# A change to a kernel

A Trainium2 kernel in Tile. Each change is traced through the code before it is run; then its result is given, and at the end why.

## The inputs

From the reference program:

~~~python
D_MODEL = 1024
BATCH = 1
SEQ = 1024
DEPTH = 2
N_A = DEPTH // 2
N_B = DEPTH - N_A
N_HEADS = 16
HEAD_DIM = D_MODEL // N_HEADS
CONV_W = 31
FFN_DIM = 2816
FFN_CONV_W = 3
PLE_DIM = 256
Q_BLOCK = 128
LN_EPS = 1e-5
DN_ALPHA = (2.0 * DEPTH) ** 0.25
DN_BETA = (8.0 * DEPTH) ** -0.25
kernel_name = "yoco_conformer_stickbreaking_hybrid"
_drawn_inputs = setup_inputs
def setup_inputs(seed: int = 0) -> dict:
    key = jax.random.key(seed)
    ks = jax.random.split(key, 32)
    D, F = D_MODEL, FFN_DIM
    def nrm(k, shape, scale):
        return jax.random.normal(k, shape, jnp.float32) * scale
    return {
        "x": nrm(ks[0], (BATCH, SEQ, D), 1.0),
        "p": nrm(ks[1], (DEPTH, BATCH, SEQ, PLE_DIM), 1.0),
        "a_pw1_w": nrm(ks[2], (N_A, D, 2 * D), D ** -0.5),
        "a_pw1_b": nrm(ks[3], (N_A, 2 * D), 0.02),
        "a_dw_w": nrm(ks[4], (N_A, CONV_W, D), CONV_W ** -0.5),
        "a_dw_b": nrm(ks[5], (N_A, D), 0.02),
        "a_ln_g": 1.0 + nrm(ks[6], (N_A, D), 0.02),
        "a_ln_b": nrm(ks[7], (N_A, D), 0.02),
        "a_pw2_w": nrm(ks[8], (N_A, D, D), D ** -0.5 * DN_BETA),
        "a_pw2_b": nrm(ks[9], (N_A, D), 0.02),
        "b_wq": nrm(ks[10], (N_B, D, D), D ** -0.5),
        "kv_wk": nrm(ks[11], (D, D), D ** -0.5),
        "kv_wv": nrm(ks[12], (D, D), D ** -0.5 * DN_BETA),
        "b_wo": nrm(ks[13], (N_B, D, D), D ** -0.5 * DN_BETA),
        "ln_mix_g": 1.0 + nrm(ks[14], (DEPTH, D), 0.02),
        "ln_mix_b": nrm(ks[15], (DEPTH, D), 0.02),
        "ffn_w_up": nrm(ks[16], (DEPTH, D, F), D ** -0.5),
        "ffn_w_gate": nrm(ks[17], (DEPTH, D, F), D ** -0.5),
        "ffn_conv_w": nrm(ks[18], (DEPTH, FFN_CONV_W, F), FFN_CONV_W ** -0.5),
        "ffn_conv_b": nrm(ks[19], (DEPTH, F), 0.02),
        "ffn_w_down": nrm(ks[20], (DEPTH, F, D), F ** -0.5 * DN_BETA),
        "ple_w_gate": nrm(ks[21], (DEPTH, D, D), D ** -0.5),
        "ple_w_proj": nrm(ks[22], (DEPTH, PLE_DIM, D), PLE_DIM ** -0.5 * DN_BETA),
        "ln_ffn_g": 1.0 + nrm(ks[23], (DEPTH, D), 0.02),
        "ln_ffn_b": nrm(ks[24], (DEPTH, D), 0.02),
    }
def setup_inputs(seed=0):
    import zlib
    import numpy as np
    out = dict(_drawn_inputs(seed))
    spreads = {}
    factors = {'a_pw1_b': 8.0,
     'a_dw_b': 6.757,
     'a_ln_g': 62.629,
     'a_ln_b': 66.828,
     'a_pw2_b': 23.549,
     'ffn_conv_b': 8.0}
    for name, (base, spread) in spreads.items():
        noise = np.random.default_rng([zlib.crc32(name.encode()), seed]).standard_normal(out[name].shape)
        drawn = base * np.exp(spread * noise) if base else spread * noise
        out[name] = __import__('jax').numpy.asarray(drawn.astype(out[name].dtype))
    for name, factor in factors.items():
        out[name] = (out[name] * factor).astype(out[name].dtype)
    return out
~~~

## The kernel

This version passes the check below.

~~~python
from contextlib import ExitStack
import concourse.bass as bass
import concourse.tile as tile
from concourse import mybir
from concourse._compat import with_exitstack
from concourse.masks import make_identity
F32 = mybir.dt.float32
F32R = mybir.dt.float32r
I32 = mybir.dt.int32
BF16 = mybir.dt.bfloat16
AF = mybir.ActivationFunctionType
ALU = mybir.AluOpType
PSUM = bass.MemoryType.PSUM
DRAM = bass.MemoryType.DRAM
P = 128
D = 1024
S = 1024
KT = 8
HALF = 512
H = 16
DH = 64
CONV_W = 31
PAD = CONV_W - 1
F = 2816
FT = F // P
PLE = 256
EPS = 1e-5
ALPHA = (2.0 * 2) ** 0.25
NEG = -1.0e30
@with_exitstack
def trunk_kernel(ctx: ExitStack, tc, x, p, a_pw1_w, a_pw1_b, a_dw_w, a_dw_b, a_ln_g, a_ln_b, a_pw2_w, a_pw2_b,
                 b_wq, kv_wk, kv_wv, b_wo, ln_mix_g, ln_mix_b, ffn_w_up, ffn_w_gate, ffn_conv_w, ffn_conv_b,
                 ffn_w_down, ple_w_gate, ple_w_proj, ln_ffn_g, ln_ffn_b, out, stop=None):
    nc = tc.nc
    x2d = x[0]
    out2d = out[0]
    def pool(name, bufs=1, stack=ctx, **kw):
        return stack.enter_context(tc.tile_pool(name=name, bufs=bufs, reuse_waits="tile", **kw))
    const = pool("const")
    xtp = pool("xtp", 4)
    rawp = pool("rawp", 3)
    dram = pool("dram", 1, space=DRAM)
    def sub_l(eng, l, full, h):
        eng.tensor_tensor(out=l, in0=full, in1=h.bitcast(F32), op=ALU.subtract)
    def f32v(ap):
        return ap.bitcast(F32)
    ident = const.tile([P, P], F32, name="ident")
    make_identity(nc, ident)
    identb = const.tile([P, P], BF16, name="identb")
    nc.vector.tensor_copy(out=identb, in_=ident)
    maskb = const.tile([P, P], BF16, name="maskb")
    nc.gpsimd.memset(maskb, 0.0)
    nc.gpsimd.affine_select(out=maskb, in_=maskb, pattern=[[-1, P]], compare_op=ALU.is_gt, fill=NEG,
                            base=0, channel_multiplier=1)
    zero = const.tile([P, 1], F32, name="zero")
    nc.gpsimd.memset(zero, 0.0)
    vec_a = const.tile([P, P], F32, name="vec_a")
    vec_b = const.tile([P, 88], F32, name="vec_b")
    dwc = const.tile([P, KT, CONV_W], F32, name="dwc")
    def w_slab(src, kts, cols):
        return src.rearrange("(k p) n -> p k n", p=P)[:, kts, cols]
    class Weights:
        def __init__(self, wp):
            self.wp = wp
        def load(self, src, shape):
            a, b = shape
            n = a * b
            raw = rawp.tile([P, 1024], F32, name="raw")
            rv = raw[:, 0:n].rearrange("p (a b) -> p a b", a=a)
            nc.sync.dma_start(out=rv, in_=src)
            h = self.wp.tile([P, 1024], F32R, name="wh")
            l = self.wp.tile([P, 1024], F32R, name="wl")
            nc.scalar.copy(out=h[:, 0:n], in_=raw[:, 0:n])
            sub_l(nc.gpsimd, l[:, 0:n], raw[:, 0:n], h[:, 0:n])
            return (h[:, 0:n].rearrange("p (a b) -> p a b", a=a),
                    l[:, 0:n].rearrange("p (a b) -> p a b", a=a))
    def mm3(o, sh, sl, mh, ml, first, last):
        nc.tensor.matmul(out=o, lhsT=sh, rhs=mh, start=first, stop=False)
        nc.tensor.matmul(out=o, lhsT=sh, rhs=ml, start=False, stop=False)
        nc.tensor.matmul(out=o, lhsT=sl, rhs=mh, start=False, stop=last)
    def new_xT():
        return [[xtp.tile([P, KT, HALF], F32R, name="xT") for _ in range(2)] for _ in range(2)]
    def to_T(psp, src, xT, t):
        half, tt = divmod(t, 4)
        ps = psp.tile([P, 1024], F32, name="big")
        for k in range(KT):
            nc.tensor.transpose(out=ps[:, k * P:(k + 1) * P], in_=src[:, k * P:(k + 1) * P], identity=ident)
        pv = ps.rearrange("p (k t) -> p k t", k=KT)
        h, l = (xT[half][i][:, :, tt * P:(tt + 1) * P] for i in range(2))
        nc.scalar.copy(out=h, in_=pv)
        sub_l(nc.vector, l, pv, h)
    def bcast(pl, vec):
        t = pl.tile([P, 1024], F32, name="gb")
        nc.sync.dma_start(out=t, in_=vec.rearrange("(o n) -> o n", o=1).broadcast_to([P, 1024]))
        return t
    def ln_stats(pl, src):
        st = pl.tile([P, 2, 6], F32, name="st")
        for i in range(2):
            nc.vector.bn_stats(out=st[:, i, :], in_=src[:, i * HALF:(i + 1) * HALF])
        mv = pl.tile([P, 2], F32, name="mv")
        nc.vector.bn_aggr(out=mv, in_=st)
        ve = pl.tile([P, 1], F32, name="ve")
        nc.vector.tensor_scalar(out=ve, in0=mv[:, 1:2], scalar1=EPS, scalar2=None, op0=ALU.add)
        rstd = pl.tile([P, 1], F32, name="rstd")
        tmp = pl.tile([P, 1], F32, name="nt")
        nc.vector.tensor_scalar(out=tmp.bitcast(I32), in0=ve.bitcast(I32), scalar1=1, scalar2=None,
                                op0=ALU.logical_shift_right)
        nc.vector.tensor_scalar(out=rstd.bitcast(I32), in0=tmp.bitcast(I32), scalar1=-1.0, scalar2=float(0x5f3759df),
                                op0=ALU.mult, op1=ALU.add)
        for _ in range(3):
            nc.vector.scalar_tensor_tensor(out=tmp, in0=rstd, scalar=ve, in1=rstd, op0=ALU.mult, op1=ALU.mult)
            nc.vector.tensor_scalar(out=tmp, in0=tmp, scalar1=-0.5, scalar2=1.5, op0=ALU.mult, op1=ALU.add)
            nc.vector.tensor_tensor(out=rstd, in0=rstd, in1=tmp, op=ALU.mult)
        return mv, rstd
    def layer_norm(pl, src, dst, g, b):
        mv, rstd = ln_stats(pl, src)
        nc.vector.scalar_tensor_tensor(out=dst, in0=src, scalar=mv[:, 0:1], in1=g, op0=ALU.subtract, op1=ALU.mult)
        nc.vector.scalar_tensor_tensor(out=dst, in0=dst, scalar=rstd, in1=b, op0=ALU.mult, op1=ALU.add)
    def ffn_phase(i, xT, res, g, b, sb, wts, psp, finish):
        small = sb
        bias = vec_a if i == 0 else vec_b
        off = 40 if i == 0 else 0
        def cw(f, j):
            return bias[:, off + j * FT + f:off + j * FT + f + 1]
        def cb(f):
            return bias[:, off + 66 + f:off + 66 + f + 1]
        pT = [[sb.tile([P, S], F32R, name=nm, bufs=4) for _ in range(2)] for nm in ("hid_h", "hid_l")]
        for t2 in range(4):
            raw = rawp.tile([P, 1024], F32, name="raw")
            rv = raw[:, 0:512].rearrange("p (t e) -> p t e", t=2)
            nc.sync.dma_start(out=rv, in_=p[i, 0, t2 * 256:(t2 + 1) * 256, :].rearrange("(t p) e -> p t e", p=P))
            ps = psp.tile([P, HALF], F32, name="sm")
            for j in range(2):
                for t in range(2):
                    nc.tensor.transpose(out=ps[:, j * 256 + t * P:j * 256 + (t + 1) * P],
                                        in_=rv[:, t, j * P:(j + 1) * P], identity=ident)
            for j in range(2):
                h, l = (pT[q][j][:, t2 * 256:(t2 + 1) * 256] for q in range(2))
                nc.scalar.copy(out=h, in_=ps[:, j * 256:(j + 1) * 256])
                sub_l(nc.vector, l, ps[:, j * 256:(j + 1) * 256], h)
        def ple_tile(q, t, wg, wj):
            half, tt = divmod(t, 4)
            ts = slice(tt * P, (tt + 1) * P)
            ps = psp.tile([P, HALF], F32, name="sm")
            xh, xl = xT[half]
            for k in range(KT):
                wh, wl = wg[k // 4]
                mm3(ps[:, 0:256], xh[:, k, ts], xl[:, k, ts], wh[:, k % 4, :], wl[:, k % 4, :], k == 0, k == KT - 1)
            wh, wl = wj
            for k in range(2):
                mm3(ps[:, 256:512], pT[0][k][:, t * P:(t + 1) * P], pT[1][k][:, t * P:(t + 1) * P],
                    wh[:, k, :], wl[:, k, :], k == 0, k == 1)
            sg = sb.tile([P, 256], F32, name="sg", bufs=2)
            nc.scalar.activation(out=sg, in_=ps[:, 0:256], func=AF.Sigmoid)
            nc.vector.tensor_tensor(out=sg, in0=ps[:, 256:512], in1=sg, op=ALU.mult)
            rv = res[t][:, q * 256:(q + 1) * 256]
            nc.vector.scalar_tensor_tensor(out=rv, in0=rv, scalar=ALPHA, in1=sg, op0=ALU.mult, op1=ALU.add)
        for halves, qs in (((0, 1), (0, 1)), ((1, 0), (2, 3))):
            ws = {}
            for half in halves:
                for q in qs:
                    if q not in ws:
                        cs = slice(q * 256, (q + 1) * 256)
                        wg = [wts.load(w_slab(ple_w_gate[i], slice(kk * 4, kk * 4 + 4), cs), (4, 256))
                              for kk in range(2)]
                        ws[q] = (wg, wts.load(w_slab(ple_w_proj[i], slice(0, 2), cs), (2, 256)))
                    for t in range(half * 4, half * 4 + 4):
                        ple_tile(q, t, *ws[q])
        def up(f):
            cs = slice(f * P, (f + 1) * P)
            pss = []
            for w in (ffn_w_gate, ffn_w_up):
                wh, wl = wts.load(w_slab(w[i], slice(0, KT), cs), (KT, P))
                ps = psp.tile([P, 1024], F32, name="big")
                for half in range(2):
                    xh, xl = xT[half]
                    for k in range(KT):
                        mm3(ps[:, half * HALF:(half + 1) * HALF], wh[:, k, :], wl[:, k, :], xh[:, k, :], xl[:, k, :],
                            k == 0, k == KT - 1)
                pss.append(ps)
            pg, pu = pss
            acc = sb.tile([P, S], F32, name="acc", bufs=2)
            nc.scalar.activation(out=acc, in_=pg, func=AF.Identity, bias=cb(f), scale=cw(f, 2))
            for sh, j in ((1, 1), (2, 0)):
                nc.vector.scalar_tensor_tensor(out=acc[:, sh:], in0=pg[:, 0:S - sh], scalar=cw(f, j), in1=acc[:, sh:],
                                               op0=ALU.mult, op1=ALU.add)
            nc.scalar.activation(out=acc, in_=acc, func=AF.Silu)
            nc.vector.tensor_tensor(out=acc, in0=acc, in1=pu, op=ALU.mult)
            h = sb.tile([P, S], F32R, name="hid_h", bufs=4)
            l = sb.tile([P, S], F32R, name="hid_l", bufs=4)
            nc.scalar.copy(out=h, in_=acc)
            sub_l(nc.vector, l, acc, h)
            return h, l
        def down_w(f):
            return wts.load(ffn_w_down[i][f * P:(f + 1) * P, :].rearrange("p (a n) -> p a n", a=1), (1, 1024))
        def down(hids, dws, halves):
            n = len(hids)
            for half in halves:
                for t in range(half * 4, half * 4 + 4):
                    ts = slice(t * P, (t + 1) * P)
                    for c in range(2):
                        cs = slice(c * HALF, (c + 1) * HALF)
                        ps = psp.tile([P, HALF], F32, name="sm")
                        for j, ((h, l), (wh, wl)) in enumerate(zip(hids, dws)):
                            mm3(ps, h[:, ts], l[:, ts], wh[:, 0, cs], wl[:, 0, cs], j == 0, j == n - 1)
                        rv = res[t][:, cs]
                        nc.vector.tensor_tensor(out=rv, in0=rv, in1=ps, op=ALU.add)
        groups = [(2 * j, 2 * j + 1) for j in range(FT // 2)]
        pend = []
        for j, (f0, f1) in enumerate(groups):
            hids = [up(f0), up(f1)]
            if pend:
                down(*pend.pop(), (0, 1))
            pend.append((hids, [down_w(f0), down_w(f1)]))
        down(*pend.pop(), (0, 1))
        for t in range(8):
            layer_norm(small, res[t], res[t], g, b)
            finish(t)
    class Both:
        def __init__(self, big, sm):
            self.big, self.sm = big, sm
        def tile(self, shape, dt, name):
            return (self.big if name == "big" else self.sm).tile(shape, dt, name=name)
    with ExitStack() as l0:
        wts = Weights(pool("wp", 6, l0))
        resp = pool("resp", 8, l0)
        xT = new_xT()
        x1T = [None, None]
        hb = []
        res = []
        with ExitStack() as ph:
            sb = pool("cv", 1, ph)
            ps_c = pool("ps_c", 2, ph, space=PSUM)
            stage = sb.tile([P, P], F32, name="stage", bufs=2)
            nc.sync.dma_start(out=stage[0:16], in_=a_pw1_b[0].rearrange("(k p) -> k p", p=P))
            nc.sync.dma_start(out=stage[16:24], in_=a_dw_b[0].rearrange("(k p) -> k p", p=P))
            nc.sync.dma_start(out=stage[24:32], in_=a_ln_g[0].rearrange("(k p) -> k p", p=P))
            nc.sync.dma_start(out=stage[32:40], in_=a_ln_b[0].rearrange("(k p) -> k p", p=P))
            nc.sync.dma_start(out=stage[40:106], in_=ffn_conv_w[0].rearrange("w (k p) -> (w k) p", p=P))
            nc.sync.dma_start(out=stage[106:128], in_=ffn_conv_b[0].rearrange("(k p) -> k p", p=P))
            ps = ps_c.tile([P, HALF], F32, name="sm")
            nc.tensor.transpose(out=ps[:, 0:P], in_=stage, identity=ident)
            nc.vector.tensor_copy(out=vec_a, in_=ps[:, 0:P])
            stage = sb.tile([P, P], F32, name="stage", bufs=2)
            nc.sync.dma_start(out=stage[0:66], in_=ffn_conv_w[1].rearrange("w (k p) -> (w k) p", p=P))
            nc.sync.dma_start(out=stage[66:88], in_=ffn_conv_b[1].rearrange("(k p) -> k p", p=P))
            ps = ps_c.tile([P, HALF], F32, name="sm")
            nc.tensor.transpose(out=ps[:, 0:88], in_=stage[0:88], identity=ident[0:88, 0:88])
            nc.vector.tensor_copy(out=vec_b, in_=ps[:, 0:88])
            for q in range(2):
                stage = sb.tile([P, P], F32, name="stage", bufs=2)
                for c in range(4):
                    nc.sync.dma_start(out=stage[c * CONV_W:(c + 1) * CONV_W],
                                      in_=a_dw_w[0][:, (q * 4 + c) * P:(q * 4 + c + 1) * P])
                ps = ps_c.tile([P, HALF], F32, name="sm")
                n = 4 * CONV_W
                nc.tensor.transpose(out=ps[:, 0:n], in_=stage[0:n], identity=ident[0:n, 0:n])
                nc.vector.tensor_copy(out=dwc[:, q * 4:(q + 1) * 4, :],
                                      in_=ps[:, 0:n].rearrange("p (c w) -> p c w", c=4))
            for t in range(8):
                raw = rawp.tile([P, 1024], F32, name="raw")
                nc.sync.dma_start(out=raw, in_=x2d[t * P:(t + 1) * P, :])
                to_T(ps_c, raw, xT, t)
            for c in range(KT):
                wa = wts.load(w_slab(a_pw1_w[0], slice(0, KT), slice(c * P, (c + 1) * P)), (KT, P))
                wg = wts.load(w_slab(a_pw1_w[0], slice(0, KT), slice(D + c * P, D + (c + 1) * P)), (KT, P))
                hbt = resp.tile([P, PAD + S], F32, name="res")
                hb.append(hbt)
                nc.gpsimd.memset(hbt[:, 0:PAD], 0.0)
                for half in range(2):
                    xh, xl = xT[half]
                    ps = ps_c.tile([P, 1024], F32, name="big")
                    for o, (wh, wl) in ((HALF, wg), (0, wa)):
                        for k in range(KT):
                            mm3(ps[:, o:o + HALF], wh[:, k, :], wl[:, k, :], xh[:, k, :], xl[:, k, :], k == 0, k == KT - 1)
                    hs = hbt[:, PAD + half * HALF:PAD + (half + 1) * HALF]
                    nc.scalar.activation(out=hs, in_=ps[:, HALF:], func=AF.Sigmoid, bias=vec_a[:, 8 + c:9 + c])
                    nc.vector.scalar_tensor_tensor(out=hs, in0=ps[:, 0:HALF], scalar=vec_a[:, c:c + 1], in1=hs,
                                                   op0=ALU.add, op1=ALU.mult)
            gbp = pool("gbc", 3, ph)
            b2, g1, b1 = bcast(gbp, a_pw2_b[0]), bcast(gbp, ln_mix_g[0]), bcast(gbp, ln_mix_b[0])
            def depthwise(half):
                ys = []
                for c in range(KT):
                    y = sb.tile([P, HALF], F32, name="y", bufs=8)
                    o = half * HALF
                    nc.vector.tensor_scalar(out=y, in0=hb[c][:, o:o + HALF], scalar1=dwc[:, c, 0:1],
                                            scalar2=vec_a[:, 16 + c:17 + c], op0=ALU.mult, op1=ALU.add)
                    for j in range(1, CONV_W):
                        nc.vector.scalar_tensor_tensor(out=y, in0=hb[c][:, o + j:o + j + HALF], scalar=dwc[:, c, j:j + 1],
                                                       in1=y, op0=ALU.mult, op1=ALU.add)
                    ys.append(y)
                return ys
            def conv_ln(half, ys):
                yns = []
                for tt in range(4):
                    ps = ps_c.tile([P, 1024], F32, name="big")
                    for c in range(KT):
                        nc.tensor.transpose(out=ps[:, c * P:(c + 1) * P], in_=ys[c][:, tt * P:(tt + 1) * P],
                                            identity=ident)
                    mv, rstd = ln_stats(sb, ps)
                    nb = sb.tile([P, 1], F32, name="nb")
                    nc.vector.scalar_tensor_tensor(out=nb, in0=mv[:, 0:1], scalar=-1.0, in1=rstd, op0=ALU.mult,
                                                   op1=ALU.mult)
                    yn = sb.tile([P, 1024], F32, name="yn", bufs=4)
                    nc.scalar.activation(out=yn, in_=ps, func=AF.Identity, bias=nb, scale=rstd)
                    yns.append(yn)
                hh = xtp.tile([P, KT, HALF], F32R, name="xT")
                hl = xtp.tile([P, KT, HALF], F32R, name="xT")
                for c in range(KT):
                    ps = ps_c.tile([P, HALF], F32, name="sm")
                    for tt in range(4):
                        nc.tensor.transpose(out=ps[:, tt * P:(tt + 1) * P], in_=yns[tt][:, c * P:(c + 1) * P],
                                            identity=ident)
                    sl = sb.tile([P, HALF], F32, name="sl", bufs=2)
                    nc.scalar.activation(out=sl, in_=ps, func=AF.Silu, bias=vec_a[:, 32 + c:33 + c],
                                         scale=vec_a[:, 24 + c:25 + c])
                    nc.scalar.copy(out=hh[:, c, :], in_=sl)
                    sub_l(nc.gpsimd, hl[:, c, :], sl, hh[:, c, :])
                return hh, hl
            def pw2(half, hh, hl):
                ts4 = range(half * 4, half * 4 + 4)
                for t in ts4:
                    r = resp.tile([P, PAD + S], F32, name="res")[:, 0:1024]
                    nc.sync.dma_start(out=r, in_=x2d[t * P:(t + 1) * P, :])
                    nc.vector.scalar_tensor_tensor(out=r, in0=r, scalar=ALPHA, in1=b2, op0=ALU.mult, op1=ALU.add)
                    res.append(r)
                for cc in range(4):
                    cs = slice(cc * 256, (cc + 1) * 256)
                    ws = [wts.load(w_slab(a_pw2_w[0], slice(kk * 4, kk * 4 + 4), cs), (4, 256)) for kk in range(2)]
                    for t in ts4:
                        tl = slice((t % 4) * P, (t % 4 + 1) * P)
                        ps = ps_c.tile([P, HALF], F32, name="sm")
                        for k in range(KT):
                            wh, wl = ws[k // 4]
                            mm3(ps[:, 0:256], hh[:, k, tl], hl[:, k, tl], wh[:, k % 4, :], wl[:, k % 4, :],
                                k == 0, k == KT - 1)
                        rv = res[t][:, cs]
                        nc.vector.tensor_tensor(out=rv, in0=rv, in1=ps[:, 0:256], op=ALU.add)
                for t in ts4:
                    layer_norm(sb, res[t], res[t], g1, b1)
                x1T[half] = [xtp.tile([P, KT, HALF], F32R, name="xT") for _ in range(2)]
                for t in ts4:
                    to_T(ps_c, res[t], x1T, t)
            for half in range(2):
                ys = depthwise(half)
                hh, hl = conv_ln(half, ys)
                pw2(half, hh, hl)
        if stop == "x1":
            for t in range(8):
                nc.sync.dma_start(out=out2d[t * P:(t + 1) * P, :], in_=res[t])
            return
        x2d_dram = dram.tile([S, D], F32, name="x2_dram")
        with ExitStack() as ph:
            sb = pool("f0", 1, ph)
            ps_big = pool("ps_f0", 2, ph, space=PSUM)
            ps_sm = pool("ps_f0s", 4, ph, space=PSUM)
            psp = Both(ps_big, ps_sm)
            gbp = pool("gbf", 2, ph)
            g2, b2 = bcast(gbp, ln_ffn_g[0]), bcast(gbp, ln_ffn_b[0])
            x2T = [None, None]
            def finish(t):
                nc.sync.dma_start(out=x2d_dram[t * P:(t + 1) * P, :], in_=res[t])
                if t % 4 == 0:
                    x2T[t // 4] = [xtp.tile([P, KT, HALF], F32R, name="xT") for _ in range(2)]
                to_T(psp, res[t], x2T, t)
            ffn_phase(0, x1T, res, g2, b2, sb, wts, psp, finish)
        if stop == "x2":
            for t in range(8):
                nc.sync.dma_start(out=out2d[t * P:(t + 1) * P, :], in_=res[t])
            return
    o_dram = dram.tile([D, S], F32, name="o_dram")
    with ExitStack() as ph:
        sb = pool("at", 1, ph)
        wts = Weights(pool("wpa", 4, ph))
        ps_z = pool("ps_z", 2, ph, space=PSUM)
        ps_t = pool("ps_t", 2, ph, space=PSUM)
        ps_p = pool("ps_p", 1, ph, space=PSUM)
        def proj_qk(w, hp, scale):
            wh, wl = wts.load(w_slab(w, slice(0, KT), slice(hp * P, (hp + 1) * P)), (KT, P))
            h = sb.tile([P, S], F32R, name="qk_h", bufs=4)
            l = sb.tile([P, S], F32R, name="qk_l", bufs=4)
            for half in range(2):
                hs = slice(half * HALF, (half + 1) * HALF)
                ps = ps_p.tile([P, HALF], F32, name="pj")
                xh, xl = x2T[half]
                for k in range(KT):
                    mm3(ps, wh[:, k, :], wl[:, k, :], xh[:, k, :], xl[:, k, :], k == 0, k == KT - 1)
                nc.scalar.activation(out=h[:, hs], in_=ps, func=AF.Copy, scale=scale)
                nc.vector.scalar_tensor_tensor(out=l[:, hs], in0=ps, scalar=scale, in1=f32v(h[:, hs]),
                                               op0=ALU.mult, op1=ALU.subtract)
            return h, l
        def proj_v(q):
            cs = slice(q * 256, (q + 1) * 256)
            ws = [wts.load(w_slab(kv_wv, slice(kk * 4, kk * 4 + 4), cs), (4, 256)) for kk in range(2)]
            vs = [sb.tile([P, KT, 2, P], F32R, name="v", bufs=3) for _ in range(2)]
            for t in range(8):
                half, tt = divmod(t, 4)
                ts = slice(tt * P, (tt + 1) * P)
                xh, xl = x2T[half]
                ps = ps_p.tile([P, HALF], F32, name="pj")
                for k in range(KT):
                    wh, wl = ws[k // 4]
                    mm3(ps[:, 0:256], xh[:, k, ts], xl[:, k, ts], wh[:, k % 4, :], wl[:, k % 4, :], k == 0, k == KT - 1)
                for j in range(2):
                    for s in range(2):
                        pv = ps[:, (2 * j + s) * DH:(2 * j + s + 1) * DH]
                        h = vs[j][:, t, s, s * DH:(s + 1) * DH]
                        nc.scalar.copy(out=h, in_=pv)
                        sub_l(nc.vector, vs[j][:, t, s, (1 - s) * DH:(2 - s) * DH], pv, h)
            return vs
        def z_row(q, k, s, qb):
            sl = slice(s * DH, (s + 1) * DH)
            n = (qb + 1) * P
            ps = ps_z.tile([P, 1024], F32, name="z")
            qs = slice(qb * P, (qb + 1) * P)
            for c0 in range(0, n, HALF):
                w = max(256, min(HALF, n - c0))
                diag = n <= c0 + HALF
                for j, (a, b) in enumerate(((0, 0), (0, 1), (1, 0))):
                    nc.tensor.matmul(out=ps[:, c0:c0 + w], lhsT=q[a][sl, qs], rhs=k[b][sl, c0:c0 + w],
                                     start=(j == 0), stop=(j == 2 and not diag))
                if diag:
                    nc.tensor.matmul(out=ps[:, n - P:n], lhsT=identb, rhs=maskb, start=False, stop=True)
            a = sb.tile([P, S], F32, name="a", bufs=6)
            r = sb.tile([P, S], F32, name="rr", bufs=2)
            nc.scalar.activation(out=a[:, 0:n], in_=ps[:, 0:n], func=AF.Sigmoid)
            nc.scalar.activation(out=ps[:, 0:n], in_=ps[:, 0:n], func=AF.Sigmoid, scale=-1.0)
            nc.vector.tensor_tensor_scan(out=r[:, 1:n][:, ::-1], data0=ps[:, 1:n][:, ::-1],
                                         data1=zero.broadcast_to([P, n - 1]), initial=1.0, op0=ALU.mult, op1=ALU.add)
            nc.gpsimd.tensor_tensor(out=a[:, 0:n - 1], in0=a[:, 0:n - 1], in1=r[:, 1:n], op=ALU.mult)
            return a
        def unit(hp, s, half, q, k, v):
            rows = [z_row(q, k, s, half * 4 + i) for i in range(4)]
            av = ps_p.tile([P, HALF], F32, name="av")
            nkb = half * 4 + 4
            for kb in range(nkb):
                i0 = max(kb - half * 4, 0)
                n0 = i0 * P
                ps = ps_t.tile([P, HALF], F32, name="tp")
                for i in range(i0, 4):
                    nc.tensor.transpose(out=ps[:, i * P:(i + 1) * P], in_=rows[i][:, kb * P:(kb + 1) * P],
                                        identity=ident)
                ah = sb.tile([P, HALF], F32R, name="ah", bufs=3)
                al = sb.tile([P, HALF], F32R, name="al", bufs=3)
                nc.scalar.copy(out=ah[:, n0:], in_=ps[:, n0:])
                sub_l(nc.vector, al[:, n0:], ps[:, n0:], ah[:, n0:])
                nc.tensor.matmul(out=av[:, n0:], lhsT=v[:, kb, s, :], rhs=ah[:, n0:], start=(kb == 0), stop=False)
                nc.tensor.matmul(out=av[:, n0:], lhsT=v[:, kb, s, :], rhs=al[:, n0:], start=False, stop=(kb == nkb - 1))
            m = slice(s * DH, (s + 1) * DH)
            e = slice((1 - s) * DH, (2 - s) * DH)
            o = sb.tile([P, HALF], F32, name="o", bufs=2)
            nc.scalar.copy(out=o[m, :], in_=av[e, :])
            nc.vector.tensor_tensor(out=o[m, :], in0=o[m, :], in1=av[m, :], op=ALU.add)
            r0 = hp * P + s * DH
            nc.sync.dma_start(out=o_dram[r0:r0 + DH, half * HALF:(half + 1) * HALF], in_=o[m, :])
        def proj(hp):
            if hp % 2 == 0:
                vs.extend(proj_v(hp // 2))
            return proj_qk(b_wq[0], hp, 1.0 / DH ** 0.5), proj_qk(kv_wk, hp, 1.0)
        vs = []
        cur = proj(0)
        for hp in range(8):
            q, k = cur
            for half in range(2):
                for s in range(2):
                    unit(hp, s, half, q, k, vs[hp])
            if hp < 7:
                cur = proj(hp + 1)
    with ExitStack() as l1:
        wts = Weights(pool("wp1", 6, l1))
        resp = pool("resp1", 8, l1)
        res = [None] * 8
        x3T = [None, None]
        with ExitStack() as ph:
            sb = pool("wo", 1, ph)
            ps_o = pool("ps_o", 2, ph, space=PSUM)
            gbp = pool("gbo", 2, ph)
            g, b = bcast(gbp, ln_mix_g[1]), bcast(gbp, ln_mix_b[1])
            for half in range(2):
                oT = [xtp.tile([P, KT, HALF], F32R, name="xT") for _ in range(2)]
                for kk in range(4):
                    raw = rawp.tile([P, 1024], F32, name="raw")
                    rv = raw.rearrange("p (k t) -> p k t", k=2)
                    nc.sync.dma_start(out=rv, in_=o_dram.rearrange("(k p) t -> p k t", p=P)[
                        :, 2 * kk:2 * kk + 2, half * HALF:(half + 1) * HALF])
                    h, l = (oT[j][:, 2 * kk:2 * kk + 2, :] for j in range(2))
                    nc.scalar.copy(out=h, in_=rv)
                    sub_l(nc.vector, l, rv, h)
                ts4 = range(half * 4, half * 4 + 4)
                for t in ts4:
                    res[t] = resp.tile([P, 1024], F32, name="res")
                    nc.sync.dma_start(out=res[t], in_=x2d_dram[t * P:(t + 1) * P, :])
                for cc in range(4):
                    cs = slice(cc * 256, (cc + 1) * 256)
                    ws = [wts.load(w_slab(b_wo[0], slice(kk * 4, kk * 4 + 4), cs), (4, 256)) for kk in range(2)]
                    for t in ts4:
                        tl = slice((t % 4) * P, (t % 4 + 1) * P)
                        ps = ps_o.tile([P, HALF], F32, name="sm")
                        for kx in range(KT):
                            wh, wl = ws[kx // 4]
                            mm3(ps[:, 0:256], oT[0][:, kx, tl], oT[1][:, kx, tl], wh[:, kx % 4, :], wl[:, kx % 4, :],
                                kx == 0, kx == KT - 1)
                        rv = res[t][:, cs]
                        nc.vector.scalar_tensor_tensor(out=rv, in0=rv, scalar=ALPHA, in1=ps[:, 0:256],
                                                       op0=ALU.mult, op1=ALU.add)
                x3T[half] = [xtp.tile([P, KT, HALF], F32R, name="xT") for _ in range(2)]
                for t in ts4:
                    layer_norm(sb, res[t], res[t], g, b)
                    to_T(ps_o, res[t], x3T, t)
        if stop == "x3":
            for t in range(8):
                nc.sync.dma_start(out=out2d[t * P:(t + 1) * P, :], in_=res[t])
            return
        with ExitStack() as ph:
            sb = pool("f1", 1, ph)
            ps_big = pool("ps_f1", 2, ph, space=PSUM)
            ps_sm = pool("ps_f1s", 4, ph, space=PSUM)
            gbp = pool("gbf1", 2, ph)
            g, b = bcast(gbp, ln_ffn_g[1]), bcast(gbp, ln_ffn_b[1])
            def finish1(t):
                nc.sync.dma_start(out=out2d[t * P:(t + 1) * P, :], in_=res[t])
            ffn_phase(1, x3T, res, g, b, sb, wts, Both(ps_big, ps_sm), finish1)
_INS = ["x", "p", "a_pw1_w", "a_pw1_b", "a_dw_w", "a_dw_b", "a_ln_g", "a_ln_b", "a_pw2_w", "a_pw2_b",
        "b_wq", "kv_wk", "kv_wv", "b_wo", "ln_mix_g", "ln_mix_b", "ffn_w_up", "ffn_w_gate", "ffn_conv_w", "ffn_conv_b",
        "ffn_w_down", "ple_w_gate", "ple_w_proj", "ln_ffn_g", "ln_ffn_b"]
def kernel(**inputs):
    import numpy as _np
    import concourse.bacc as _bacc
    from concourse.bass_utils import run_bass_kernel_spmd as _run
    nc = _bacc.Bacc("TRN2", target_bir_lowering=False, num_devices=1, dynamic_dma_scratch_size=1024)
    arrays, args = {}, []
    for name in _INS:
        a = _np.ascontiguousarray(inputs[name])
        arrays[f"in_{name}"] = a
        args.append(nc.dram_tensor(f"in_{name}", a.shape, mybir.dt.from_np(a.dtype), kind="ExternalInput").ap())
    args.append(nc.dram_tensor("out_0", (1, S, D), F32, kind="ExternalOutput").ap())
    with tile.TileContext(nc) as tc:
        trunk_kernel(tc, *args)
    r = _run(nc, [arrays], core_ids=[0])
    return r.results[0]["out_0"]
~~~

## The check

Each version is built for the chip and then run in the instruction-level simulator with its race detector on. The run must end, and the outputs must be finite and agree with the reference within bounds. A version can fail by a data race, a semaphore race, a deadlock, NaN or inf, wrong values, a read of memory that it has not written, or a refusal by the build. The simulator fills memory that was never written with NaN and refuses most reads of bytes that still belong to an earlier tile. Tile gives a tile its slot at its first write; tiles of one tag take their slots in the order in which the code first writes them, while other ready work may be reordered; a deadlock over slots is found when the kernel is built.

## Change 1, to the kernel above

~~~diff
--- before.py
+++ after.py
@@ -27,6 +27,7 @@
 EPS = 1e-5
 ALPHA = (2.0 * 2) ** 0.25
 NEG = -1.0e30
+N_DVE = 21
 @with_exitstack
 def trunk_kernel(ctx: ExitStack, tc, x, p, a_pw1_w, a_pw1_b, a_dw_w, a_dw_b, a_ln_g, a_ln_b, a_pw2_w, a_pw2_b,
                  b_wq, kv_wk, kv_wv, b_wo, ln_mix_g, ln_mix_b, ffn_w_up, ffn_w_gate, ffn_conv_w, ffn_conv_b,
@@ -224,13 +225,14 @@
     with ExitStack() as l0:
         wts = Weights(pool("wp", 6, l0))
         resp = pool("resp", 8, l0)
+        psp = Both(pool("ps_big", 2, l0, space=PSUM), pool("ps_sm", 4, l0, space=PSUM))
         xT = new_xT()
         x1T = [None, None]
         hb = []
         res = []
         with ExitStack() as ph:
             sb = pool("cv", 1, ph)
-            ps_c = pool("ps_c", 2, ph, space=PSUM)
+            ps_c = psp
             stage = sb.tile([P, P], F32, name="stage", bufs=2)
             nc.sync.dma_start(out=stage[0:16], in_=a_pw1_b[0].rearrange("(k p) -> k p", p=P))
             nc.sync.dma_start(out=stage[16:24], in_=a_dw_b[0].rearrange("(k p) -> k p", p=P))
@@ -281,14 +283,26 @@
             b2, g1, b1 = bcast(gbp, a_pw2_b[0]), bcast(gbp, ln_mix_g[0]), bcast(gbp, ln_mix_b[0])
             def depthwise(half):
                 ys = []
+                o = half * HALF
                 for c in range(KT):
+                    def tap(j):
+                        return hb[c][:, o + j:o + j + HALF], dwc[:, c, j:j + 1]
+                    yp = sb.tile([P, HALF], F32, name="yp", bufs=2)
+                    v, w = tap(N_DVE)
+                    nc.scalar.activation(out=yp, in_=v, func=AF.Identity, scale=w, bias=vec_a[:, 16 + c:17 + c])
+                    for j in range(N_DVE + 1, CONV_W):
+                        v, w = tap(j)
+                        pr = sb.tile([P, HALF], F32, name="pr", bufs=3)
+                        nc.scalar.mul(pr, v, w)
+                        nc.gpsimd.tensor_tensor(out=yp, in0=yp, in1=pr, op=ALU.add)
+                    acc = psp.tile([P, HALF], F32, name="sm")
+                    v, w = tap(0)
+                    nc.vector.tensor_scalar(out=acc, in0=v, scalar1=w, scalar2=None, op0=ALU.mult)
+                    for j in range(1, N_DVE):
+                        v, w = tap(j)
+                        nc.vector.scalar_tensor_tensor(out=acc, in0=v, scalar=w, in1=acc, op0=ALU.mult, op1=ALU.add)
                     y = sb.tile([P, HALF], F32, name="y", bufs=8)
-                    o = half * HALF
-                    nc.vector.tensor_scalar(out=y, in0=hb[c][:, o:o + HALF], scalar1=dwc[:, c, 0:1],
-                                            scalar2=vec_a[:, 16 + c:17 + c], op0=ALU.mult, op1=ALU.add)
-                    for j in range(1, CONV_W):
-                        nc.vector.scalar_tensor_tensor(out=y, in0=hb[c][:, o + j:o + j + HALF], scalar=dwc[:, c, j:j + 1],
-                                                       in1=y, op0=ALU.mult, op1=ALU.add)
+                    nc.vector.tensor_tensor(out=y, in0=acc, in1=yp, op=ALU.add)
                     ys.append(y)
                 return ys
             def conv_ln(half, ys):
@@ -353,9 +367,6 @@
         x2d_dram = dram.tile([S, D], F32, name="x2_dram")
         with ExitStack() as ph:
             sb = pool("f0", 1, ph)
-            ps_big = pool("ps_f0", 2, ph, space=PSUM)
-            ps_sm = pool("ps_f0s", 4, ph, space=PSUM)
-            psp = Both(ps_big, ps_sm)
             gbp = pool("gbf", 2, ph)
             g2, b2 = bcast(gbp, ln_ffn_g[0]), bcast(gbp, ln_ffn_b[0])
             x2T = [None, None]
~~~

### Trace

1. The hunks in order.
- `N_DVE = 21`: a new constant, the tap at which the work is split.
- `psp = Both(...)` opened in `l0`: PSUM pools `ps_big` (2 bufs, tag `big`, [128,1024] fp32) and `ps_sm` (4 bufs, tag `sm`, [128,512] fp32).
- `ps_c = psp`: pool `ps_c` is gone; its `sm` tag goes from 2 slots to 4.
- `depthwise`: new SBUF tags `yp` (2 bufs) and `pr` (3 bufs) in pool `cv`; taps 21..30 on ScalarE and GpSimd; taps 0..20 on VectorE into PSUM tile `acc`, tag `sm`; a last add into `y`.
- Pools `ps_f0` and `ps_f0s` removed; `ffn_phase(0, ...)` and `finish` use the `l0` `psp`.

2. PSUM banks. `big` is 4 KiB per partition, 2 banks, times 2 slots: 4 banks. `sm` is 2 KiB, 1 bank, times 4: 4 banks. Total 8 of 8. Does another PSUM pool overlap? None is opened inside `l0` any more. `ps_z`, `ps_t` and `ps_p` open after `with ExitStack() as l0` ends. Every `ps_c.tile` call, those in `to_T` included, passes shape, dtype and `name=`, which fits `Both.tile(self, shape, dt, name)`, and the class is defined above `l0`.

3. SBUF during the `cv` phase, bytes per partition, old version.
- `const`: `ident` 512, `identb` 256, `maskb` 256, `zero` 4, `vec_a` 512, `vec_b` 352, `dwc` 8×31×4 = 992; with 32-byte padding 2912.
- `xtp`: 4 × 8×512×4 = 65536.
- `rawp`: 3 × 4096 = 12288.
- `wp`: `wh` and `wl`, 6 × 4096 each = 49152.
- `resp`: 1054×4 = 4216, padded 4224, × 8 = 33792.
- `cv`: `stage` 1024, `y` 8×2048 = 16384, `yn` 4×4096 = 16384, `sl` 2×2048 = 4096; `st` 64, `mv`, `ve`, `rstd`, `nt`, `nb` 32 each, 224 together. Sum 38112.
- `gbc`: 3 × 4096 = 12288.
Running sum: 2912 + 65536 = 68448; 80736; 129888; 163680; 201792; 214080.

4. That total against the limit. The Trainium skill, "SBUF — State Buffer", gives 224 KiB active (229376 bytes) and about 208 KiB (212992) once a 16 KiB descriptor scratch is reserved. 214080 is above 212992, yet the old version builds. The kernel's own line resolves it: `dynamic_dma_scratch_size=1024` shrinks the scratch, leaving 229376 − 1024 = 228352. The change adds `yp` 2×2048 = 4096 and `pr` 3×2048 = 6144, so 10240. New total 224320, margin 4032 bytes. A cross-check on the limit from the passing FFN phase: the first five pools 163680, `hid_h`/`hid_l` 32768, `acc` 8192, `sg` 2048, statistics 192, `gbf` 8192: 215072, also above 208 KiB. The printed lines give a fit with under 4 KiB to spare.

5. Tap coverage. VectorE: `tap(0)` then `range(1, 21)`, taps 0..20. ScalarE: `tap(21)` then `range(22, 31)`, taps 21..30. All 31 appear once. The bias `vec_a[:, 16 + c:17 + c]` is added once, in the Identity activation, which computes `w·v + bias`. Columns: half 0, tap 0 reads `hb[c][:, 0:512]`; tap 21 reads 21:533; half 1, tap 30 reads 542:1054, the tile's full width PAD + S = 1054. Columns 0:30 come from `memset(hbt[:, 0:PAD], 0.0)`, the rest from the two `hs` writes. `tap` captures `c` but is called within the same trip. Only the summation order differs, all in fp32.

6. First writes. `yp` is written whole by the activation before `gpsimd.tensor_tensor(out=yp, in0=yp, in1=pr)` reads it. Each `pr` is written whole by `nc.scalar.mul` before that add. `acc` is written whole by `tensor_scalar(out=acc, ...)` before tap 1 reads it as `in1`. `y` is written once from `acc` and `yp`. `dwc` and `vec_a` are filled at the head of the phase.

7. Operand legality.
- The Trainium skill, "PSUM — Partial Sum Buffer", allows a VectorE instruction at most one tensor input from PSUM, demands 4-byte dtypes for its PSUM writes, and bars GpSimd from PSUM. In the tap loop `in0=v` is SBUF, `in1=acc` is the one PSUM input, the output is fp32. In the last add `acc` is PSUM, `yp` SBUF.
- GpSimd touches `yp` and `pr` only, both from `sb`, pool `cv` in SBUF.
- `nc.scalar.mul(pr, v, w)` takes a [128,1] fp32 operand as multiplier. The Trainium skill, "ScalarE: Activation LUTs", lets the scale be a per-partition pointer. The builder of `mul` is not printed, so whether it forwards an access pattern is not shown.

8. Do stale written-bits bite now that VectorE writes `sm` banks? `acc` is never a matmul target, so bits play no part in its sum. Later tenants of the bank: transposes in `conv_ln` and `ffn_phase`, and `mm3` groups in `pw2`, `ple_tile` and `down` with `start=first` on their first matmul, which overwrite what they later read. In `ple_tile` the group on columns 0:256 ends before the `start` of the 256:512 group, and only bits are cleared.

9. Bank conflicts. `acc` is one whole bank and VectorE alone accesses it during its life: 21 writes, then the final read. The hand-over to the next `sm` tile goes through the slot release.

10. Slot cycles. `pr`: per `c`, 9 tiles over 3 slots; tile n+3 waits for the GpSimd add of tile n, which needs only `yp` and earlier adds. `yp`: trip c = 2 waits for the final add of c = 0, which needs `acc` 0, a free `y` slot and the finished `yp` 0. In half 0 all 8 `y` slots are free. `acc`: c = 4 takes the slot of c = 0, freed by the same add. Half 1: `y` 8+c waits for the `conv_ln(0)` transposes of `ys[c]`, which need `big` slots only. Could half-1 `acc` tiles seize all four `sm` slots ahead of `conv_ln(0)` and `pw2(0)`? Tiles of one tag are first written in code order, so they follow those 8 + 16 tiles.

11. An older cycle that the new `sm` use could tighten: `pw2(0)` allocates four `res` tiles while `hb[0..7]` appear to hold all 8 `resp` slots, and `depthwise(1)` still reads `hb`. In the old version, `depthwise(1)` could run ahead of `pw2(0)`: its `y` tiles wait only on `conv_ln(0)`, after which `hb[c]` is released and `r` gets its slot. In the new version this corrects step 10. `hb[0]` is released only after the half-1 taps, among them `tensor_scalar(out=acc, in0=v, ...)`. That `acc` has tag `sm` and is written after the 16 `sm` tiles of `pw2(0)`. Those use 4 slots; the first is freed by `tensor_tensor(out=rv, in0=rv, in1=ps[:, 0:256])`, which reads `res[0]`. `res[0]` is the ninth `res` tile and needs the slot of an `hb`. So: `res[0]` waits on `hb` release, `hb` on half-1 `acc`, `acc` on the fifth to sixteenth `pw2(0)` tile, the fifth on an add that needs `res[0]`. No `hb[c]` escapes, since each has half-1 VectorE taps into an `acc`.

12. The removed FFN pools take no wait with them beyond the pool boundary; `big` and `sm` keep 2 and 4 slots there.

13. Weighing. The cycle of step 11 holds on every schedule, as it rests on slot counts (8 `res`, 4 `sm`) and first-write order, and a slot deadlock is found at build. The SBUF margin of 4032 bytes and the pointer operand of `scalar.mul` are only possible refusals. The forecast is a deadlock over the `res` and `sm` slots, reported when the kernel is built.

Verdict before the run: it deadlocks (chance of passing: 4 in 100).

### Result

The version deadlocked.

~~~text
DeadlockException: Deadlock detected!
Tile res_1805 (needed by I-1806, InstDMACopy from kernel.py::339) is waiting for a slot of tag 'res' (without tag= or offset=, a tile's tag is its name) of pool 'resp' (bufs=8); all of that tag's slots are held by res_1062, res_250, res_366, res_482, res_598, res_714, res_830, res_946.
Tile yp_2521 (needed by I-2522, InstActivation from kernel.py::292) is waiting for a slot of tag 'yp' (without tag= or offset=, a tile's tag is its name) of pool 'cv' (bufs=2); all of that tag's slots are held by yp_2415, yp_2468.
Tile pr_2532 (needed by I-2533, InstActivation from kernel.py::296) is waiting for a slot of tag 'pr' (without tag= or offset=, a tile's tag is its name) of pool 'cv' (bufs=3); all of that tag's slots are held by pr_2523, pr_2526, pr_2529.
Tile sm_1945 (needed by I-1946, InstMatmult from kernel.py::79) is waiting for a slot of tag 'sm' (without tag= or offset=, a tile's tag is its name) of pool 'ps_sm' (bufs=4); all of that tag's slots are held by sm_1829, sm_1855, sm_1881, sm_1907.
Tile wh_3059 (needed by I-3061, InstTensorCopy from kernel.py::74) is waiting for a slot of tag 'wh' (without tag= or offset=, a tile's tag is its name) of pool 'wp' (bufs=6); all of that tag's slots are held by wh_1935, wh_1941, wh_2051, wh_2057, wh_2167, wh_2173.
Tile raw_3179 (needed by I-3180, InstDMACopy from kernel.py::71) is waiting for a slot of tag 'raw' (without tag= or offset=, a tile's tag is its name) of pool 'rawp' (bufs=3); all of that tag's slots are held by raw_3057, raw_3063, raw_3173.
If the tiles on a line above must be live at the same time, raise bufs= for their tag or give some of them another tag.
  line 549, in kernel: with tile.TileContext(nc) as tc:
~~~

## Trying a fix

Step 11 found this cycle: `res_1805` is its ninth `res` tile, behind eight `hb` tiles; `sm_1945` waits behind four `pw2(0)` tiles, `sm_1829` to `sm_1907`. The `yp` and `pr` lines are the stalled half-1 taps. Half-1 `acc` tiles must precede `pw2(0)` in code; all eight PSUM banks are taken.

~~~diff
--- before.py
+++ after.py
@@ -357,7 +357,9 @@
                 for t in ts4:
                     to_T(ps_c, res[t], x1T, t)
+            ys = depthwise(0)
             for half in range(2):
-                ys = depthwise(half)
                 hh, hl = conv_ln(half, ys)
+                if half == 0:
+                    ys = depthwise(1)
                 pw2(half, hh, hl)
         if stop == "x1":
~~~

Half-1 `acc` tiles now follow only `conv_ln(0)` in tag `sm`; their `y` slots come free through its transposes. The taps then finish, every `hb` is released and `pw2(0)` gets its `res` tiles. The order within `res`, `xT`, `y`, `yn` and `raw` stays the same. SBUF remains at 224320 bytes against 228352; the attention pools already reach 220000. The message shows the `mul` line built as InstActivation. A hidden space refusal is the main remaining risk. Chance of passing: 88 in 100.

The patched version passed the check.

The run confirms that the new order cures the slot cycle and that the space suffices; the patched version was not run on a chip. It gives up overlap: the `sm` tiles of `pw2(0)` now follow the half-1 `acc` tiles. "must precede" is false: an own two-slot tag for `acc`, with `sm` cut to 2, fits eight banks and would let the half-1 taps run ahead of `pw2(0)`. "follow only `conv_ln(0)`" omits the earlier set-up and half-0 `acc` tiles.

## Why change 1 failed

The rule comes from the check's statement: tiles of one tag are first written in code order. The eight-slot `res` tag also stands in the original kernel. There the half-1 taps wrote `y`, whose slots `conv_ln(0)` frees, so `depthwise(1)` could run ahead of `pw2(0)` and release the `hb` tiles. Giving `acc` the tag `sm` took that freedom away.

On a chip. The build stops while the instructions are being ordered, so no program exists and nothing reaches a chip.

The trace in hindsight. The forecast was right. Step 11 decided it, reopening the `sm` question that step 10 had closed on first-write order. Step 4 rested on a guess that `dynamic_dma_scratch_size=1024` sets the limit at 228352 bytes, and step 7 left open the unprinted builder of `mul`. The patched version keeps `pr`, `yp` and `nc.scalar.mul(pr, v, w)`, so the build accepts both the space and that operand; the exact margin of 4032 bytes is not shown.

To carry over. When a change moves a tile into a tag that other stages share, check whether the kernel needed that tile's stage to run ahead of code written before it in order to free a full tag. First-write order within the shared tag puts that tile behind the earlier code's tiles of the tag. This closes a slot cycle where those tiles leave it no slot and the slot it needs is freed only after the full tag is.
